# A change to a kernel

A Trainium2 kernel in raw Bass for eight cores. Each change is traced through the code before it is run; then its result is given, and at the end why.

## The inputs

From the reference program:

~~~python
D_MODEL = 2048
BATCH = 1
SEQ = 256
DEPTH = 1
CHUNK = 64
MEM_LEN = 256
Q_BLOCK = 128
TOKEN_BLOCK = 128
EPS = 1e-6
ROPE_THETA = 10000.0
A_WIDTH = D_MODEL // 2
A_HEADS = 8
A_HEAD_DIM = A_WIDTH // A_HEADS
IDX_HEADS = 16
IDX_DIM = 64
TOP_K_MAX = 256
POOL_WIDTH = D_MODEL // 4
POOL_WINDOWS = (2, 4, 8, 16)
POOL_GROUP = POOL_WIDTH // 4
M_WIDTH = D_MODEL // 4
M_HEADS = 4
M_HEAD_DIM = M_WIDTH // M_HEADS
IN_SPLITS = (A_WIDTH, A_WIDTH, A_WIDTH, IDX_HEADS * IDX_DIM, IDX_DIM, IDX_HEADS, POOL_WIDTH, M_WIDTH)
IN_WIDTH = 3 * A_WIDTH + IDX_HEADS * IDX_DIM + IDX_DIM + IDX_HEADS + POOL_WIDTH + M_WIDTH
MIX_WIDTH = A_WIDTH + POOL_WIDTH + M_WIDTH
PEER_HEADS = 8
N_KEYS = 128
N_EXPERTS = N_KEYS * N_KEYS
PEER_TOPK = 16
PEER_KEY_DIM = 256
kernel_name = 'hybrid_dsa_pool_mem_peer_block'
_drawn_inputs = setup_inputs
def setup_inputs(seed: int = 0) -> dict:
    key = jax.random.key(seed)
    ks = jax.random.split(key, 20)
    f32 = jnp.float32
    def nrm(k, shape, scale):
        return jax.random.normal(k, shape, f32) * scale
    def gain(k, shape):
        return 1.0 + 0.02 * jax.random.normal(k, shape, f32)
    L = DEPTH
    return {
        'x': jax.random.normal(ks[0], (BATCH, SEQ, D_MODEL), f32),
        'mem': jax.random.normal(ks[1], (BATCH, MEM_LEN, D_MODEL), f32),
        'attn_norm_gain': gain(ks[2], (L, D_MODEL)),
        'w_in': nrm(ks[3], (L, D_MODEL, IN_WIDTH), D_MODEL ** -0.5),
        'q_norm_gain': gain(ks[4], (L, A_HEAD_DIM)),
        'k_norm_gain': gain(ks[5], (L, A_HEAD_DIM)),
        'pool_w': nrm(ks[6], (L, len(POOL_WINDOWS), POOL_GROUP, POOL_GROUP), POOL_GROUP ** -0.5),
        'pool_scale': gain(ks[7], (L, POOL_WIDTH)),
        'mem_norm_gain': gain(ks[8], (L, D_MODEL)),
        'w_mem_kv': nrm(ks[9], (L, D_MODEL, 2 * M_WIDTH), D_MODEL ** -0.5),
        'mq_norm_gain': gain(ks[10], (L, M_HEAD_DIM)),
        'mk_norm_gain': gain(ks[11], (L, M_HEAD_DIM)),
        'w_out': nrm(ks[12], (L, MIX_WIDTH, D_MODEL), MIX_WIDTH ** -0.5),
        'ffn_norm_gain': gain(ks[13], (L, D_MODEL)),
        'peer_w_q': nrm(ks[14], (L, D_MODEL, PEER_HEADS * PEER_KEY_DIM), D_MODEL ** -0.5),
        'peer_sub_keys_1': nrm(ks[15], (L, N_KEYS, PEER_KEY_DIM // 2), (PEER_KEY_DIM // 2) ** -0.5),
        'peer_sub_keys_2': nrm(ks[16], (L, N_KEYS, PEER_KEY_DIM // 2), (PEER_KEY_DIM // 2) ** -0.5),
        'peer_u': nrm(ks[17], (L, N_EXPERTS, D_MODEL), D_MODEL ** -0.5),
        'peer_v': nrm(ks[18], (L, N_EXPERTS, D_MODEL), 0.5),
    }
def setup_inputs(seed=0):
    import zlib
    import numpy as np
    out = dict(_drawn_inputs(seed))
    spreads = {}
    factors = {'q_norm_gain': 14.053,
     'k_norm_gain': 11.666,
     'mem_norm_gain': 6.411,
     'mq_norm_gain': 6.713,
     'mk_norm_gain': 7.367,
     'pool_scale': 8.0,
     'ffn_norm_gain': 5.012}
    for name, (base, spread) in spreads.items():
        noise = np.random.default_rng([zlib.crc32(name.encode()), seed]).standard_normal(out[name].shape)
        drawn = base * np.exp(spread * noise) if base else spread * noise
        out[name] = jnp.asarray(drawn.astype(out[name].dtype))
    for name, factor in factors.items():
        out[name] = (out[name] * factor).astype(out[name].dtype)
    return out
~~~

## The kernel

This version passes the check below. Parts that the changes do not touch are left out, as marked.

~~~python
from contextlib import ExitStack
import concourse.bass as bass
from concourse import mybir
import numpy as np
F32 = mybir.dt.float32
F32R = mybir.dt.float32r
U32 = mybir.dt.uint32
ALU = mybir.AluOpType
ACT = mybir.ActivationFunctionType
AX_X = mybir.AxisListType.X
CORES = 8
P = 128
D = 2048
S = 256
T = S // CORES
J = P // T
SB = S // P
KT = D // P
C = D // J
HALF = C // 2
EPS = 1e-6
A_HEADS, M_HEADS, IDX_HEADS, DH = 8, 4, 16, 128
POOL_WINDOWS = (2, 4, 8, 16)
PEER_HEADS, N_KEYS, TOPK = 8, 128, 16
N_EXPERTS = N_KEYS * N_KEYS
GROUPS = PEER_HEADS // J
PICKS = GROUPS * TOPK
ENGINES, MOVED, ROOM = 16, 2, 3
SHARED = (8, 4)
NOWHERE = 65536.0
SEL_W = T + J * T
KI_W = 64 + IDX_HEADS
ATT_TOPK = 64
ATT_SCALE = 128.0 ** -0.5
IDX_SCALE = 64.0 ** -0.5
NOT_ADMISSIBLE = -1e38
TAKEN = -3e38
MASKED = -1e30
EARLY = [("gain_a", KT)]
SEL = [("sel", SEL_W)]
LATE = [("gain_m", KT), ("adm", S // 64), ("rope_k", SB * 2 * 64), ("rope_q", 2 * 64),
        ("iota", TOPK), ("pool_w", J * P), ("keys", 2 * N_KEYS), ("lower_engines", ENGINES + 1), ("pad_late", 11)]
SPREAD = [("head_gain", 4 * DH), ("pool_scale", P), ("resid", C), ("ident", P)]
WIDTH = dict(EARLY + SEL + LATE + SPREAD)
FIRST, N_EARLY, N_CONST = {}, 0, 0
for _name, _w in EARLY + SEL + LATE + SPREAD:
    FIRST[_name] = N_CONST
    N_CONST += _w
N_EARLY = FIRST["sel"]
N_LATE, N_SPREAD = FIRST["sel"] + SEL_W, FIRST["head_gain"]
UNITS = []
for _i in range(8):
    UNITS += [("k", _i), ("o1", 2 * _i), ("o1", 2 * _i + 1)]
UNITS += [("o2", _i) for _i in range(3)] + [("km", 0)] + [("o2", _i) for _i in range(3, 8)] + [("km", 1)]
UNITS += [("v", _i) for _i in range(8)]
UNITS += [("wo", _i) for _i in range(2)] + [("km", 2)] + [("wo", _i) for _i in range(2, 5)] + [("km", 3)] + [("wo", _i) for _i in range(5, 12)]
UNITS += [("vm", _i) for _i in range(4)] + [("wo", _i) for _i in range(12, KT)]
UNITS += [(f"wq{_g}", _i) for _g in range(GROUPS) for _i in range(8)]
N_WEIGHTS = len(UNITS)
UNITS += [(f"u{_g}", _i) for _g in range(GROUPS) for _i in range(TOPK)]
V1_TILES = [("v1", _i) for _i in range(MOVED, 10)] + [("moved", _i) for _i in range(ROOM)] + [("v1", _i) for _i in range(10, TOPK)]
UNITS += [("v0", _i) for _i in range(TOPK)] + V1_TILES
AT = {u: n for n, u in enumerate(UNITS)}
IS_U = [u[0] in ("u0", "u1") for u in UNITS]
PE_COUNT = [sum(not x for x in IS_U[:n + 1]) for n in range(len(UNITS))]
U_COUNT = [sum(IS_U[:n + 1]) for n in range(len(UNITS))]
UNIT = 2048
SLOTS = 10
EXTRA_BEFORE = {AT["km", 1]: ["ownT", "kz", "kT"], AT["v", 0]: ["x_rows0", "x_rows1"],
                AT["vm", 0]: ["mem_rows0", "mem_rows1"]}
EXTRA = [x for n in sorted(EXTRA_BEFORE) for x in EXTRA_BEFORE[n]]
SLOT_OF, FREED, LOADS = [], [], []
NOT_GATHERED = [SLOTS + EXTRA.index(x) for x in ("mem_rows0", "mem_rows1")]
def _assign_slots():
    free = [(i, None) for i in range(SLOTS)]
    done = 0
    for n in range(len(UNITS)):
        if n >= N_WEIGHTS:
            free = [x for x in free if x[0] not in NOT_GATHERED]
        while not free:
            free += [(SLOTS + EXTRA.index(x), x) for x in EXTRA_BEFORE.get(done, [])]
            if n < N_WEIGHTS or SLOT_OF[done] not in NOT_GATHERED:
                free.append((SLOT_OF[done], done))
            done += 1
        at, freed = free.pop(0)
        SLOT_OF.append(at)
        FREED.append(freed)
        LOADS.append(sum(SLOT_OF[m] == at for m in range(n + 1) if (m < N_WEIGHTS) == (n < N_WEIGHTS)))
_assign_slots()
def build(nc, a, out):
    with ExitStack() as ctx:
        def sb(name, shape, dt=F32):
            return ctx.enter_context(nc.sbuf_tensor(name, shape, dt))[tuple(slice(None) for _ in shape)]
        def sem(name):
            return ctx.enter_context(nc.semaphore(name))
        ring = sb("ring", [P, SLOTS, UNIT])
        x_rows = sb("x_rows", [P, SB, D])
        mem_rows = sb("mem_rows", [P, SB, D])
        with ExitStack() as split:
            def sb_split(name, shape):
                return split.enter_context(nc.sbuf_tensor(name, shape, F32R))[tuple(slice(None) for _ in shape)]
# ... lines 102 to 117 left out
        def const(name):
            return cst[:, FIRST[name]:FIRST[name] + WIDTH[name]]
# ... lines 120 to 127 left out
        keys = const("keys").rearrange("p (w n) -> p w n", w=2)
        iota, pool_scale, resid, lower_engines = const("iota"), const("pool_scale"), const("resid"), const("lower_engines")
        x_own, x_junk = x_rows[:, SB - 1, :], mem_rows[:, 0, :]
        mem_junk = tmp[:, :, :].rearrange("p a n -> p (a n)")
# ... lines 132 to 185 left out
        def routing(g):
            r = region_r[:, g, :]
            at = [0]
            def take(n):
                at[0] += n
                return r[:, at[0] - n:at[0]]
            return {
# ... lines 193 to 199 left out
                "ab_f": take(32).rearrange("p (w k) -> p w k", w=2),
                "sel": take(512).rearrange("p (w k m) -> p w k m", w=2, k=TOPK),
                "i12": take(32).rearrange("p (w k) -> p w k", w=2),
                "e": take(16).bitcast(U32), "g": take(16), "sum": take(1), "inv": take(1),
                "h": take(16), "act": take(16), "w": take(16),
            }
        routed = [routing(g) for g in range(GROUPS)]
        spread_w = [spare_b[:, 512 * (g + 1):512 * (g + 2)].rearrange("p (k t) -> p k t", k=TOPK) for g in range(GROUPS)]
        listed = mem_rows[:, :, :].rearrange("p b d -> p (b d)")
        numbers, place_of = kiz[:, :, :].rearrange("p b f -> p (b f)"), fold[:, 0:PICKS]
# ... lines 210 to 216 left out
        def cols(g):
            return slice(TOPK * (GROUPS - 1 - g), TOPK * (GROUPS - g))
        def shares(g):
            return slice(SHARED[0] * g, SHARED[0] * g + SHARED[g])
        qcs_flat, kidup_flat = qcs[:, :, :, :].rearrange("p n g f -> p (n g f)"), kidup[:, :, :].rearrange("p b f -> p (b f)")
        at_share = [qcs_flat[:, 128 * g:128 * g + SHARED[g] * TOPK].rearrange("p (s k) -> p s k", s=SHARED[g]) for g in range(GROUPS)]
        at_value = [kidup_flat[:, 128 * g:128 * g + SHARED[g] * TOPK].rearrange("p (s k) -> p s k", s=SHARED[g]) for g in range(GROUPS)]
        to_tile = [score[:, :].rearrange("p (s k) -> p s k", s=SHARED[0]),
                   kiT[:, 0:SHARED[1] * TOPK].rearrange("p (s k) -> p s k", s=SHARED[1])]
        to_row = [tmp[:, 0, :].rearrange("p (s r) -> p s r", s=SHARED[0]), tmp[:, 1, 0:SHARED[1] * P].rearrange("p (s r) -> p s r", s=SHARED[1])]
        to_token = [region_b[:, 1024 * i:1024 * (i + 1)] for i in range(2)]
        result = own1
        w_ki_flat = w_ki[:, :, :].rearrange("p k n -> p (k n)")
        to_place = w_ki_flat[:, 0:MOVED * ROOM * P].rearrange("p (m c r) -> p m c r", m=MOVED, c=ROOM)
        spread_moved = w_ki_flat[:, 768:768 + ROOM * T].rearrange("p (c t) -> p c t", c=ROOM)
        tiny = w_ki_flat[:, 864:]
        n_bounds = ENGINES + 1
        dropped, step_up, spare_rows, most, least = (tiny[:, i:i + 1] for i in range(5))
        excess, bounds, bounds_u = tiny[:, 16:16 + n_bounds], tiny[:, 40:40 + n_bounds], tiny[:, 64:64 + n_bounds].bitcast(U32)
        per_engine, even = tiny[:, 88:88 + ENGINES], tiny[:, 104:104 + n_bounds]
        is_below = tiny[:, 128:128 + MOVED * ENGINES].rearrange("p (m e) -> p m e", m=MOVED)
        bound_below = tiny[:, 160:160 + MOVED * ENGINES].rearrange("p (m e) -> p m e", m=MOVED)
        on_engine, first_of, nth, half, later_tile, in_tile, upper, target = (tiny[:, 192 + MOVED * i:192 + MOVED * (i + 1)] for i in range(8))
        tile_target = tiny[:, 208:208 + MOVED * ROOM].rearrange("p (m c) -> p m c", m=MOVED)
        moved_row, unfilled = tiny[:, 216:216 + MOVED], tiny[:, 220:220 + ROOM]
        half_row, half_at = tiny[:, 228:230].bitcast(U32), tiny[:, 232:234]
        moved_expert = tiny[:, 224:224 + ROOM].bitcast(U32)
        acc = ctx.enter_context(nc.psum_tensor("acc", [P, 4 * 512], F32))
        bank = [acc[:, i * 512:(i + 1) * 512] for i in range(4)]
        bank += [ctx.enter_context(nc.psum_tensor(f"bank{i}", [P, 512], F32))[:, :] for i in range(4, 8)]
# ... lines 247 to 282 left out
        gelu_done, act_ready = sem("gelu_done"), sem("act_ready")
        iotas_done, list_psum, list_evac, v_marked = (sem(x) for x in ("iotas_done", "list_psum", "list_evac", "v_marked"))
        to_token_ready, to_token_used, shared_psum = (sem(x) for x in ("to_token_ready", "to_token_used", "shared_psum"))
        balance_ready, balance_psum = sem("balance_ready"), sem("balance_psum")
        last_half_in, half_summed = sem("last_half_in"), sem("half_summed")
        result_done, out_done = sem("result_done"), sem("out_done")
        dve_step = sem("dve_step")
# ... lines 290 to 297 left out
        def slot(n):
            return place[SLOT_OF[n]]
        def slot_free(engine, n):
            m = FREED[n]
            if m in last_use:
                engine.wait_ge(*last_use[m])
            elif m is not None and IS_U[m]:
                engine.wait_ge(u_used, U_COUNT[m])
            elif m is not None:
                engine.wait_ge(pe_used, PE_COUNT[m])
        def unit_there(engine, n):
            filled = slot_in if n < N_WEIGHTS else gathered
            engine.wait_ge(filled[SLOT_OF[n]], 16 * LOADS[n])
        def quad(j):
            return slice(j * T, (j + 1) * T)
# ... lines 313 to 327 left out
                    sp.wait_ge(score_psum, 1)
                    sp.wait_ge(qm_ssq_done, 1)
                    sp.dma_start(late_rows[:, 0:C + P], a["gain_f"]).then_inc(rows_in, 16)
                if n in (5, 6):
                    b = n - 5
                    if b == 0:
                        sp.wait_ge(ssq_done, SB)
                    sp.dma_start(mem_rows[:, b, :], a["mem"][b * P:(b + 1) * P, :]).then_inc(mem_in[b], 16)
            sp.wait_ge(result_done, 2)
            sp.dma_start(out[:, HALF:C], result[:, HALF:C]).then_inc(out_done, 16)
            sp.wait_ge(out_done, 32)
        @block.gpsimd
        def _(pool):
            pool.iota(score[:, 0:P], [[1, P]], base=0, channel_multiplier=-1, allow_small_or_imprecise_dtypes=True).then_inc(iotas_done, 1)
            pool.wait_ge(h_done, 1)
            pool.iota(numbers, [[1, P]], base=0, channel_multiplier=0, allow_small_or_imprecise_dtypes=True)
            pool.iota(place_of, [[P, PICKS]], base=0, channel_multiplier=1, allow_small_or_imprecise_dtypes=True).then_inc(iotas_done, 1)
            for g in range(GROUPS):
                pool.wait_ge(experts_ready, g + 1)
                for k in range(TOPK):
                    n = AT[f"u{g}", k]
                    slot_free(pool, n)
                    pool.indirect_dma_start(
                        out=slot(n), out_offset=None, in_=a["u"],
                        in_offset=bass.IndirectOffsetOnAxis(ap=routed[g]["e"][:, k:k + 1], axis=0),
                    ).then_inc(gathered[SLOT_OF[n]], 16)
            def gather_v(n, row):
                slot_free(pool, n)
                pool.indirect_dma_start(
                    out=slot(n), out_offset=None, in_=a["v"],
                    in_offset=bass.IndirectOffsetOnAxis(ap=row, axis=0),
                    bounds_check=N_EXPERTS - 1, oob_is_err=False,
                ).then_inc(gathered[SLOT_OF[n]], 16)
            pool.wait_ge(v_marked, 1)
            for k in range(TOPK):
                at = cols(0).start + k
                gather_v(AT["v0", k], v_expert[:, at:at + 1])
            pool.wait_ge(v_marked, 2)
            for name, k in V1_TILES[:-1]:
                at = cols(1).start + k
                gather_v(AT[name, k], moved_expert[:, k:k + 1] if name == "moved" else v_expert[:, at:at + 1])
            n = AT[V1_TILES[-1]]
            slot_free(pool, n)
            for h in range(2):
                pool.indirect_dma_start(
                    out=slot(n)[:, h * D // 2:(h + 1) * D // 2], out_offset=None, in_=a["v"].rearrange("n (h d) -> (n h) d", h=2),
                    in_offset=bass.IndirectOffsetOnAxis(ap=half_row[:, h:h + 1], axis=0),
                    bounds_check=2 * N_EXPERTS - 1, oob_is_err=False,
                ).then_inc(last_half_in if h else gathered[SLOT_OF[n]], 16)
        @block.tensor
        def _(pe):
            mm, tr = nc.tensor.matmul, nc.tensor.transpose
            def used(ins):
                ins.then_inc(pe_used, 1)
            def transpose_x():
                for m in range(8):
                    b, k0 = m // 4, 4 * (m % 4)
                    if m % 4 == 0:
                        pe.wait_ge(x_in[b], 16)
                    if m >= 4:
                        pe.wait_ge(xt_evac, m - 3)
                    for i in range(4):
                        ins = tr(bank[4 + m % 4][:, i * P:(i + 1) * P], x_rows[:, b, (k0 + i) * P:(k0 + i + 1) * P], ident)
                    ins.then_inc(xt_psum, 1)
            def transpose_mem(batches):
                for m in batches:
                    b, k0 = m % 2, 4 * (m // 2)
                    if m < 2:
                        pe.wait_ge(mem_in[b], 16)
                    else:
                        pe.wait_ge(mt_evac, m - 1)
                    for i in range(4):
                        ins = tr(bank[6 + m % 2][:, i * P:(i + 1) * P], mem_rows[:, b, (k0 + i) * P:(k0 + i + 1) * P], ident)
                    ins.then_inc(mt_psum, 1)
            def keys_unit(i):
                for kt in (2 * i, 2 * i + 1):
                    pe.wait_ge(w_lo_done, kt + 1)
                    for b in range(SB):
                        rows = slice(b * P, (b + 1) * P)
                        for x, w in ((XT_hi, w_hi), (XT_hi, w_lo), (XT_lo, w_hi)):
                            for half in range(2):
                                ins = mm(bank[2 * b + half], x[:, kt, rows], w[:, kt % 2, half * 512:(half + 1) * 512],
                                         start=kt == 0 and x is XT_hi and w is w_hi, stop=kt == KT - 1 and x is XT_lo)
                    if kt % 2 == 0:
                        ins.then_inc(keys_used, 1)
                used(ins)
            def own1_unit(kt):
                n = AT["o1", kt]
                unit_there(pe, n)
                for j in range(J):
                    ins = mm(bank[4][quad(j), :], ownT[:, kt, 0:T], slot(n)[:, j * 512:(j + 1) * 512],
                             start=kt == 0, stop=kt == KT - 1)
                used(ins)
# ... lines 421 to 435 left out
            def mem_keys_unit(i):
                n = AT["km", i]
                if i == 0:
                    pe.wait_ge(k_evac, 4)
                    pe.wait_ge(mt_evac, 8)
                unit_there(pe, n)
                w = slot(n).rearrange("p (k n) -> p k n", k=4)
                for kk in range(4):
                    kt = 4 * i + kk
                    for b in range(SB):
                        ins = mm(bank[b], memT[:, kt, b * P:(b + 1) * P], w[:, kk, :], start=kt == 0, stop=kt == KT - 1)
                used(ins)
# ... lines 448 to 451 left out
            for j in range(J):
                ins = mm(bank[4][quad(j), :], sel[:, 0:T], x_own[:, j * C:(j + 1) * C], start=True, stop=True)
            ins.then_inc(own_psum, 1)
            keys_unit(0)
            pe.wait_ge(sel_done, 1)
            for m in range(6):
                if m >= 2:
                    pe.wait_ge(own_evac, m - 1)
                for i, k in enumerate(range(3 * m, min(3 * m + 3, KT))):
                    ins = mm(bank[6 + m % 2][:, i * SEL_W:(i + 1) * SEL_W], x_own[:, k * P:(k + 1) * P], sel_r, start=True, stop=True)
                ins.then_inc(own_psum, 1)
            pe.wait_ge(wki_lo_done, 1)
# ... lines 464 to 471 left out
            for i in range(1, 8):
# ... lines 473 to 475 left out
                if i == 1:
                    pe.wait_ge(ki_evac, 1)
                    for b in range(SB):
                        ins = mm(bank[5][:, S + b * 64:S + (b + 1) * 64], score[:, b * P:(b + 1) * P], fold, start=True, stop=True)
                    ins.then_inc(ki_psum, 1)
                    pe.wait_ge(rows_in, 32)
                    mm(bank[6], spread, head_gain_rows, start=True, stop=True)
                    mm(bank[7][:, 0:P], spread, pool_scale_rows, start=True, stop=True).then_inc(gains_psum, 1)
                if i == 2:
                    pe.wait_ge(ki_roped, 1)
# ... lines 486 to 508 left out
            for hh in range(2):
                for c in range(2):
                    ins = mm(bank[6 + hh][:, c * S:(c + 1) * S], qiT[64 * hh:64 * hh + 64, c, :], kiT[64 * hh:64 * hh + 64, :],
                             start=True, stop=True)
            ins.then_inc(idx_psum, 1)
            own2_unit(4)
# ... lines 515 to 534 left out
            for g in range(2):
                for j in range(J):
                    ins = mm(bank[6][quad(j), g * S:(g + 1) * S], qT[:, g, quad(j)], kT[:, 4 * g + j, :], start=True, stop=True)
            ins.then_inc(logit_psum, 1)
            for i in range(5, 8):
# ... lines 540 to 551 left out
            for m in range(8):
                if m == 1:
                    pe.wait_ge(own2T_evac, 2)
                    pe.wait_ge(late_in, 16)
                    for j in range(J):
                        ins = mm(bank[7][quad(j), 2 * P:3 * P], dT[:, quad(j)], pool_w[:, j, :], start=True, stop=True)
                    ins.then_inc(pool_psum, 1)
                    pe.wait_ge(mix_pool, 1)
# ... lines 560 to 567 left out
            def values_unit(i):
                n = AT["v", i]
                unit_there(pe, n)
                pe.wait_ge(ctx_evac, i + 1)
                w = slot(n).rearrange("p (k n) -> p k n", k=2)
                for kk in range(2):
                    kt = 2 * i + kk
                    for g in range(2):
                        for j in range(J):
                            ins = mm(bank[2 + g][quad(j), 0:P], ctxT[:, kt, g * P + j * T:g * P + (j + 1) * T],
                                     w[:, kk, (4 * g + j) * P:(4 * g + j + 1) * P], start=kt == 0, stop=kt == KT - 1)
                used(ins)
            for i in range(8):
                values_unit(i)
            def out_unit(kt):
                n = AT["wo", kt]
                unit_there(pe, n)
                for j in range(J):
                    ins = mm(bank[5][quad(j), :], mixT[:, kt, :], slot(n)[:, j * C:(j + 1) * C], start=kt == 0, stop=kt == KT - 1)
                used(ins)
# ... lines 588 to 607 left out
            for j in range(J):
                ins = mm(bank[6][quad(j), 0:S], qmT[:, quad(j)], kmT[:, j, :], start=True, stop=True)
            ins.then_inc(logit_psum, 1)
            for kt in range(10, 3 * J):
# ... lines 612 to 638 left out
            pe.wait_ge(ctxm_evac, 4)
            mm(bank[7], late_spread, gain_f_rows, start=True, stop=True).then_inc(gains_psum, 1)
            pe.wait_ge(mix_ready, 3)
            tr(bank[6][:, 0:P], mix[:, 3, :], ident).then_inc(mix_t, 1)
# ... lines 643 to 645 left out
            pe.wait_ge(h_ssq_done, 1)
            mm(bank[6][:, 0:1], tmask4[:, :, :].rearrange("p j t -> p (j t)"), h_ssq, start=True, stop=True).then_inc(h_sum, 1)
            pe.wait_ge(hn_done, 1)
            for c in range(J):
# ... lines 650 to 652 left out
            for g in range(GROUPS):
# ... lines 654 to 657 left out
                    for kk in range(2):
                        kt = 2 * i + kk
                        for j in range(J):
                            ins = mm(bank[4][quad(j), 0:2 * P] if g == 0 else bank[6][quad(j), 0:2 * P],
                                     hnT[:, kt % J, T * (kt // J):T * (kt // J + 1)],
                                     w[:, kk, j * 2 * P:(j + 1) * 2 * P], start=kt == 0, stop=kt == KT - 1)
                    used(ins)
                r = routed[g]
                pe.wait_ge(pq_evac, g + 1)
                for w in range(2):
                    ins = tr(bank[7][:, w * P:(w + 1) * P], r["qz"][:, w * P:(w + 1) * P], ident)
                ins.then_inc(pq_t, 1)
                pe.wait_ge(pqT_evac, g + 1)
                for w in range(2):
                    ins = mm(bank[7][:, 2 * P + w * P:2 * P + (w + 1) * P], r["qT"][:, w, :], keys[:, w, :], start=True, stop=True)
                ins.then_inc(pkey_psum, 1)
                if g == 0:
                    for j in range(J):
                        if j == 0:
                            pe.wait_ge(masks_done, 1)
                        ins = mm(bank[j], rep[:, j, :, :].rearrange("p r t -> p (r t)"), hn, start=True, stop=True)
                    ins.then_inc(hrep_psum, 1)
                if g + 1 < GROUPS:
                    pe.wait_ge(pkey_evac, g + 1)
            pe.wait_ge(experts_ready, GROUPS)
            for m in range(8):
                if m >= 3:
                    pe.wait_ge(list_evac, m - 2)
                for i in range(4):
                    at = 4 * m + i
                    ins = tr(bank[(4, 6, 7)[m % 3]][:, i * P:(i + 1) * P], expert[:, at:at + 1].to_broadcast([P, P]), ident)
                ins.then_inc(list_psum, 1)
            pe.wait_ge(list_evac, 8)
            for s in range(SHARED[0]):
                pe.wait_ge(to_token_ready, s + 1)
                mm(bank[4], to_row[0][:, s, :], to_token[s % 2][:, 512:1024], start=s == 0, stop=s == SHARED[0] - 1)
                mm(bank[6], to_row[0][:, s, :], to_token[s % 2][:, 0:512], start=s == 0, stop=False).then_inc(to_token_used, 1)
            pe.wait_ge(balance_ready, 1)
            mm(bank[7][:, 0:n_bounds], dropped.to_broadcast([P, P]), lower_engines, start=True, stop=True).then_inc(balance_psum, 1)
            pe.wait_ge(balance_ready, 2)
            for c in range(ROOM):
                for m in range(MOVED):
                    ins = mm(bank[7][:, 32 + c:33 + c], to_place[:, m, c, :], moved_row[:, m:m + 1], start=m == 0, stop=m == MOVED - 1)
            ins.then_inc(balance_psum, 1)
            sums = [bank[5], bank[4]]
            def tile_half(h, n, weights, last=False):
                for c in range(J):
                    at = h * D // 2 + c * HALF
                    ins = mm(sums[h][quad(c), 0:HALF], weights, slot(n)[:, at:at + HALF], start=False, stop=last)
                return ins
            def gathered_tile(n, weights):
                unit_there(pe, n)
                tile_half(0, n, weights)
                used(tile_half(1, n, weights))
            pe.wait_ge(act_ready, 1)
            for h in range(2):
                for c in range(J):
                    q = 2 * h + c // 2
                    mm(sums[h][quad(c), 0:HALF], ident[:, quad(q)], h_res[:, c % 2 * HALF:(c % 2 + 1) * HALF], start=True, stop=False)
            for k in range(TOPK):
                gathered_tile(AT["v0", k], spread_w[0][:, k, :])
                if k == 11:
                    for s in range(SHARED[1]):
                        pe.wait_ge(to_token_ready, SHARED[0] + s + 1)
                        ins = mm(bank[6], to_row[1][:, s, :], to_token[s // 2][:, s % 2 * 512:(s % 2 + 1) * 512],
                                 start=False, stop=s == SHARED[1] - 1)
                    ins.then_inc(shared_psum, 1)
            pe.wait_ge(act_ready, 2)
            for c in range(ROOM):
                for m in range(MOVED):
                    ins = mm(bank[7][:, 64 + c * T:64 + (c + 1) * T], to_place[:, m, c, :], spread_w[1][:, m, :], start=m == 0, stop=m == MOVED - 1)
            ins.then_inc(balance_psum, 1)
            pe.wait_ge(balance_ready, 3)
            for name, k in V1_TILES[:-1]:
                gathered_tile(AT[name, k], spread_moved[:, k, :] if name == "moved" else spread_w[1][:, k, :])
            name, k = V1_TILES[-1]
            n = AT[name, k]
            unit_there(pe, n)
            tile_half(0, n, spread_w[1][:, k, :], last=True).then_inc(half_summed, 1)
            pe.wait_ge(last_half_in, 16)
            tile_half(1, n, spread_w[1][:, k, :], last=True).then_inc(half_summed, 1)
        @block.scalar
        def _(act):
            def run(dst, src, function, **more):
                return nc.scalar.activation(dst, src, function, **more)
            def row_squares(rows, arrived, first, scratch):
                for b in range(SB):
                    act.wait_ge(arrived[b], 16)
                    if first + b:
                        act.wait_ge(ssq_done, first + b)
                    run(scratch, rows[:, b, :], ACT.Square, accum_out=ssq[:, first + b:first + b + 1]).then_inc(ssq_done, 1)
            def row_std(first):
                act.wait_ge(var_done, first // SB + 1)
                run(rstd[:, first:first + SB], var[:, first:first + SB], ACT.Sqrt).then_inc(std_done, 1)
            def split_keys_unit(i):
                n = AT["k", i]
                unit_there(act, n)
                for kk in range(2):
                    if i and kk == 0:
                        act.wait_ge(keys_used, i)
                    if i and kk == 1:
                        act.wait_ge(pe_used, PE_COUNT[AT["k", i - 1]])
                    run(w_hi[:, kk, :], slot(n)[:, kk * 1024:(kk + 1) * 1024], ACT.Copy).then_inc(w_hi_done, 1)
            def evac_mem(m):
                b, k0 = m % 2, 4 * (m // 2)
                act.wait_ge(mt_psum, m + 1)
                act.wait_ge(mt_evac, m)
                for i in range(4):
                    ins = run(memT[:, k0 + i, b * P:(b + 1) * P], bank[6 + m % 2][:, i * P:(i + 1) * P], ACT.Copy,
                              scale=gain_m[:, k0 + i:k0 + i + 1])
                ins.then_inc(mt_evac, 1)
            act.dma_start(cst[:, 0:N_EARLY], a["c_early"]).then_inc(const_in, 16)
# ... lines 770 to 854 left out
            def sums_evac(m):
                act.wait_ge(ctx_psum, m + 1)
                act.wait_ge(ctx_evac, m)
                for i in range(2):
                    k = 2 * m + i
                    ins = run(ctxT[:, k, :], bank[6 + m % 2][:, i * S:(i + 1) * S], ACT.Copy, scale=gain_a[:, k:k + 1])
                ins.then_inc(ctx_evac, 1)
# ... lines 862 to 923 left out
            for g in range(GROUPS):
                act.wait_ge(u_used, TOPK * (g + 1))
                run(routed[g]["act"], routed[g]["h"], ACT.Gelu).then_inc(gelu_done, 1)
            act.wait_ge(half_summed, 1)
# ... lines 928 to 931 left out
        def _(dve):
            steps = [0]
            tt, ts, stt, red = nc.vector.tensor_tensor, nc.vector.tensor_scalar, nc.vector.scalar_tensor_tensor, nc.vector.tensor_reduce
            def link(ins):
                steps[0] += 1
                ins.then_inc(dve_step, 1)
                dve.wait_ge(dve_step, steps[0])
            def variance(dst, sums, n):
                return ts(dst, sums, 1.0 / n, EPS, ALU.mult, ALU.add)
            def row_rstd(first):
                cols = slice(first, first + SB)
                dve.wait_ge(ssq_done, first + SB)
                variance(var[:, cols], ssq[:, cols], D).then_inc(var_done, 1)
                dve.wait_ge(std_done, first // SB + 1)
                nc.vector.reciprocal(rstd[:, cols], rstd[:, cols]).then_inc(rstd_done, 1)
                dve.wait_ge(rstd_done, first // SB + 1)
            def evac_mem(m):
                b, k0 = m % 2, 4 * (m // 2)
                dve.wait_ge(mt_psum, m + 1)
                if m:
                    dve.wait_ge(mt_evac, m)
                tt(memT[:, k0:k0 + 4, b * P:(b + 1) * P], bank[6 + m % 2].rearrange("p (k s) -> p k s", k=4),
                   gain_m[:, k0:k0 + 4].unsqueeze(2).to_broadcast([P, 4, P]), ALU.mult).then_inc(mt_evac, 1)
            def split_keys_unit(i):
                n = AT["k", i]
                for kk in range(2):
                    dve.wait_ge(w_hi_done, 2 * i + kk + 1)
                    tt(w_lo[:, kk, :], slot(n)[:, kk * 1024:(kk + 1) * 1024], w_hi[:, kk, :], ALU.subtract).then_inc(w_lo_done, 1)
            def rope(dst, z, cos, sin, heads, half, tA, tB):
                step_a = tt(tA, z, cos, ALU.mult)
                link(tt(tB, z, sin, ALU.mult))
                a3, b3, d3 = (v.rearrange("p (h g f) -> p h g f", g=2, f=half) for v in (tA_flat[0], tB_flat[0], dst))
                tt(d3[:, :, 0, :], a3[:, :, 0, :], b3[:, :, 1, :], ALU.subtract)
                return tt(d3[:, :, 1, :], a3[:, :, 1, :], b3[:, :, 0, :], ALU.add)
# ... lines 966 to 1085 left out
            def sums_evac(m):
                dve.wait_ge(ctx_psum, m + 1)
                if m:
                    dve.wait_ge(ctx_evac, m)
                tt(ctxT[:, 2 * m:2 * m + 2, :], bank[6 + m % 2].rearrange("p (k s) -> p k s", k=2),
                   gain_a[:, 2 * m:2 * m + 2].unsqueeze(2).to_broadcast([P, 2, S]), ALU.mult).then_inc(ctx_evac, 1)
# ... lines 1092 to 1126 left out
            def best_eight(lists, half):
                cols = slice(8 * half, 8 * half + 8)
                for values, best, where in lists:
                    ins = nc.vector.max(best[:, cols], values)
                link(ins)
                for values, best, where in lists:
                    ins = nc.vector.max_index(where[:, cols], best[:, cols], values)
                link(ins)
                if half == 0:
                    for values, best, where in lists:
                        ins = nc.vector.match_replace(values, best[:, cols], values, TAKEN)
                    link(ins)
            def route(g):
                r = routed[g]
                dve.wait_ge(pkey_evac, g + 1)
                lists = [(r["score"][:, w, :], r["best"][:, w, :], r["where"][:, w, :]) for w in range(2)]
                for half in range(2):
                    best_eight(lists, half)
                link(tt(r["cand"].rearrange("p (a c) -> p a c", a=TOPK), r["best"][:, 0, :].unsqueeze(2).to_broadcast([P, TOPK, TOPK]),
                        r["best"][:, 1, :].unsqueeze(1).to_broadcast([P, TOPK, TOPK]), ALU.add))
                nc.vector.tensor_copy(r["where_f"], r["where"])
                for half in range(2):
                    best_eight([(r["cand"], r["pick"], r["at"])], half)
                nc.vector.tensor_single_scalar(r["ab"][:, 0, :], r["at"], 4, ALU.logical_shift_right)
                link(nc.vector.tensor_single_scalar(r["ab"][:, 1, :], r["at"], 15, ALU.bitwise_and))
                link(nc.vector.tensor_copy(r["ab_f"], r["ab"]))
                link(tt(r["sel"].rearrange("p w k m -> p (w k) m"), r["ab_f"].rearrange("p w k -> p (w k)").unsqueeze(2).to_broadcast([P, 2 * TOPK, TOPK]),
                        iota.unsqueeze(1).to_broadcast([P, 2 * TOPK, TOPK]), ALU.is_equal))
                link(tt(r["sel"], r["sel"], r["where_f"].unsqueeze(2).to_broadcast([P, 2, TOPK, TOPK]), ALU.mult))
                link(red(r["i12"], r["sel"], AX_X, ALU.add))
                stt(expert[:, cols(g)], r["i12"][:, 0, :], float(N_KEYS), r["i12"][:, 1, :], ALU.mult, ALU.add)
                stt(r["e"], r["i12"][:, 0, :], float(N_KEYS), r["i12"][:, 1, :], ALU.mult, ALU.add).then_inc(experts_ready, 1)
                ts(r["g"], r["pick"], r["pick"][:, 0:1], None, ALU.subtract).then_inc(pick_shift, 1)
            def dots(g, first, end):
                for k in range(first, end):
                    n = AT[f"u{g}", k]
                    unit_there(dve, n)
                    stt(slot(n), slot(n), 1.0, acc[:, :], ALU.mult, ALU.mult, accum_out=routed[g]["h"][:, k:k + 1]).then_inc(u_used, 1)
            def find_last(g):
                for half in range(2):
                    at = slice(cols(g).start + 8 * half, cols(g).start + 8 * half + 8)
                    ins = nc.vector.max_index(found[:, at], expert[:, at], listed[:, 0:P * cols(g).stop])
                link(ins)
            def mark_shared():
# ... lines 1171 to 1178 left out
                for g in range(GROUPS):
                    ins = ts(skipped[:, cols(g)], rank[:, cols(g)], best_rank[:, 8 * g + SHARED[g] - 1:8 * g + SHARED[g]], None, ALU.is_ge)
                link(ins)
                stt(v_expert, skipped, NOWHERE, expert, ALU.mult, ALU.add).then_inc(v_marked, 1)
                ts(kept, skipped, -1.0, 1.0, ALU.mult, ALU.add)
                for g in range(GROUPS):
                    ins = tt(at_share[g], rank[:, cols(g)].unsqueeze(1).to_broadcast([P, SHARED[g], TOPK]),
                             best_rank[:, 8 * g:8 * g + SHARED[g]].unsqueeze(2).to_broadcast([P, SHARED[g], TOPK]), ALU.is_equal)
                link(ins)
                for g in range(GROUPS):
                    ins = tt(at_value[g], at_share[g], later[:, cols(g)].unsqueeze(1).to_broadcast([P, SHARED[g], TOPK]), ALU.mult)
                link(ins)
                for g in range(GROUPS):
# ... lines 1192 to 1198 left out
                for g in range(GROUPS):
                    n = to_tile[g].shape[2]
                    tt(to_tile[g], numbers[:, 0:n].unsqueeze(1).to_broadcast([P, SHARED[g], n]),
                       owner_tile[:, shares(g)].unsqueeze(2).to_broadcast([P, SHARED[g], n]), ALU.is_equal)
                    ins = tt(to_row[g], numbers.unsqueeze(1).to_broadcast([P, SHARED[g], P]),
                             owner_row[:, shares(g)].unsqueeze(2).to_broadcast([P, SHARED[g], P]), ALU.is_equal)
                link(ins)
            def weights(g):
                r = routed[g]
                dve.wait_ge(pick_exp, g + 1)
                link(nc.vector.reciprocal(r["inv"], r["sum"]))
                dve.wait_ge(gelu_done, g + 1)
                link(stt(r["w"], r["act"], r["inv"], r["g"], ALU.mult, ALU.mult))
                link(tt(at_value[g], at_share[g], r["w"].unsqueeze(1).to_broadcast([P, SHARED[g], TOPK]), ALU.mult))
                link(red(shared_w[:, shares(g)], at_value[g], AX_X, ALU.add))
                link(tt(r["w"], r["w"], kept[:, cols(g)], ALU.mult))
                tt(spread_w[g], tmask[:, :].unsqueeze(1).to_broadcast([P, TOPK, T]), r["w"].unsqueeze(2).to_broadcast([P, TOPK, T]), ALU.mult)
                link(tt(to_row[g], to_row[g], shared_w[:, shares(g)].unsqueeze(2).to_broadcast([P, SHARED[g], P]), ALU.mult))
            def spread_share(g, s):
                n = to_tile[g].shape[2]
                at = to_token[s % 2] if g == 0 else to_token[s // 2][:, s % 2 * 512:(s % 2 + 1) * 512]
                if g == 0 and s >= 2:
                    dve.wait_ge(to_token_used, s - 1)
                if g == 1 and s % 2 == 0:
                    dve.wait_ge(to_token_used, SHARED[0])
                tt(at.rearrange("p (k t) -> p k t", k=n), to_tile[g][:, s, :].unsqueeze(2).to_broadcast([P, n, T]),
                   tmask[:, :].unsqueeze(1).to_broadcast([P, n, T]), ALU.mult).then_inc(to_token_ready, 1)
            def add_shared(g):
                if g == 0:
                    dve.wait_ge(to_token_used, SHARED[0])
                else:
                    dve.wait_ge(shared_psum, 1)
                tt(spread_w[g], spread_w[g], bank[4 if g == 0 else 6].rearrange("p (k t) -> p k t", k=TOPK), ALU.add).then_inc(act_ready, 1)
            def count_dropped():
                unmoved = slice(cols(1).start + MOVED, cols(0).stop)
                link(red(dropped, skipped[:, unmoved], AX_X, ALU.add))
                ts(moved_row, skipped[:, 0:MOVED], NOWHERE, 1.0, ALU.mult, ALU.add)
                at = cols(1).start + V1_TILES[-1][1]
                for h in range(2):
                    link(ts(half_at[:, h:h + 1], skipped[:, at:at + 1], 2 * NOWHERE, float(h), ALU.mult, ALU.add))
                    link(stt(half_row[:, h:h + 1], expert[:, at:at + 1], 2.0, half_at[:, h:h + 1], ALU.mult, ALU.add))
                ts(even, numbers[:, 0:n_bounds], float(MOVED * P // ENGINES), None, ALU.mult).then_inc(balance_ready, 1)
            def place_moved():
                dve.wait_ge(balance_psum, 1)
                link(ts(step_up, bank[7][:, ENGINES:n_bounds], -1.0 / ENGINES, None, ALU.mult))
                link(stt(excess, numbers[:, 0:n_bounds], step_up, bank[7][:, 0:n_bounds], ALU.mult, ALU.add))
                link(tt(per_engine, excess[:, 1:n_bounds], excess[:, 0:ENGINES], ALU.subtract))
                red(most, per_engine, AX_X, ALU.max)
                link(red(least, per_engine, AX_X, ALU.min))
                ts(most, most, 1.0 / 7.5, 1.0, ALU.mult, ALU.max)
                link(ts(least, least, -1.0 / 15.0, None, ALU.mult))
                link(tt(spare_rows, most, least, ALU.max))
                link(nc.vector.reciprocal(spare_rows, spare_rows))
                link(stt(bounds_u, excess, spare_rows, even, ALU.mult, ALU.add))
                link(nc.vector.tensor_copy(bounds, bounds_u))
                number = place_of[:, 0:MOVED]
                link(tt(is_below, bounds[:, 1:n_bounds].unsqueeze(1).to_broadcast([P, MOVED, ENGINES]),
                        number.unsqueeze(2).to_broadcast([P, MOVED, ENGINES]), ALU.is_le))
                red(on_engine, is_below, AX_X, ALU.add)
                link(tt(bound_below, is_below, bounds[:, 1:n_bounds].unsqueeze(1).to_broadcast([P, MOVED, ENGINES]), ALU.mult))
                link(red(first_of, bound_below, AX_X, ALU.max))
                link(tt(nth, number, first_of, ALU.subtract))
                ts(half, on_engine, 7.5, 32.0, ALU.is_ge, ALU.mult)
                ts(later_tile, nth, 7.5, 8.0, ALU.is_ge, ALU.mult)
                link(ts(in_tile, nth, 15.5, 8.0, ALU.is_ge, ALU.mult))
                stt(target, on_engine, 4.0, half, ALU.mult, ALU.add)
                link(tt(later_tile, later_tile, in_tile, ALU.add))
                link(tt(in_tile, nth, later_tile, ALU.subtract))
                link(ts(upper, in_tile, 3.5, 28.0, ALU.is_ge, ALU.mult))
                link(tt(target, target, in_tile, ALU.add))
                link(tt(target, target, upper, ALU.add))
                link(stt(target, later_tile, float(P // 8), target, ALU.mult, ALU.add))
                for c in range(ROOM):
                    ins = ts(tile_target[:, :, c], target, -float(P * c), None, ALU.add)
                link(ins)
                tt(moved_row, moved_row, expert[:, 0:MOVED], ALU.add)
                tt(to_place.rearrange("p m c r -> p (m c) r"), numbers.unsqueeze(1).to_broadcast([P, MOVED * ROOM, P]),
                   tile_target.rearrange("p m c -> p (m c)").unsqueeze(2).to_broadcast([P, MOVED * ROOM, P]), ALU.is_equal).then_inc(balance_ready, 1)
            def name_moved():
                dve.wait_ge(balance_psum, 2)
                link(ts(unfilled, bank[7][:, 32:32 + ROOM], 0.5, NOWHERE, ALU.is_lt, ALU.mult))
                stt(moved_expert, bank[7][:, 32:32 + ROOM], -1.0, unfilled, ALU.add, ALU.add).then_inc(v_marked, 1)
            route(0)
            dve.wait_ge(hrep_psum, 1)
            dots(0, 0, 4)
            route(1)
            dots(0, 4, 8)
            dve.wait_ge(list_evac, 4)
            find_last(1)
            dots(0, 8, 10)
            dve.wait_ge(list_evac, 8)
            find_last(0)
            dots(0, 10, 12)
            mark_shared()
            dots(0, 12, TOPK)
            weights(0)
            for s in range(SHARED[0]):
                spread_share(0, s)
                dots(1, s, s + 1)
            add_shared(0)
            count_dropped()
            dots(1, SHARED[0], SHARED[0] + 1)
            place_moved()
            dots(1, SHARED[0] + 1, SHARED[0] + 2)
            name_moved()
            dots(1, SHARED[0] + 2, TOPK)
            weights(1)
            for s in range(SHARED[1]):
                spread_share(1, s)
            add_shared(1)
            dve.wait_ge(balance_psum, 3)
            nc.vector.tensor_copy(spread_moved.rearrange("p c t -> p (c t)"), bank[7][:, 64:64 + ROOM * T]).then_inc(balance_ready, 1)
            dve.wait_ge(half_summed, 2)
            dve.wait_ge(result_done, 1)
            nc.vector.tensor_copy(result[:, HALF:C], bank[4][:, 0:HALF]).then_inc(result_done, 1)
def constants():
    pos = np.arange(S, dtype=np.float32)
    def rope(half):
        inv = (np.float32(10000.0) ** (-np.arange(half, dtype=np.float32) / np.float32(half))).astype(np.float32)
        ang = (pos[:, None] * inv[None, :]).astype(np.float32)
        return np.stack([np.cos(ang), np.sin(ang)], axis=1).astype(np.float32)
    pool = np.zeros((J, S, S), np.float32)
    for g, w in enumerate(POOL_WINDOWS):
        for t in range(S):
            lo = max(t + 1 - w, 0)
            pool[g, lo:t + 1, t] = np.float32(1.0) / np.float32(t + 1 - lo)
            pool[g, t, t] -= 1.0
    eye = np.eye(S, dtype=np.float32)
    rope_a = rope(64)
    row = np.arange(P)
    engine = 8 * (row >> 6) + ((row >> 2) & 7)
    def by_rows(x):
        return x.reshape(SB, P, -1).transpose(1, 0, 2).reshape(P, -1)
    cores = []
    for c in range(CORES):
        order = np.argsort(np.arange(S) // 64 <= c * T // 64, kind="stable")
        own = slice(c * T, (c + 1) * T)
        sel = np.concatenate([eye[:, own]] + [pool[g][:, own] for g in range(J)], axis=1)[order]
        sel = sel[(SB - 1) * P:]
        adm = np.where(order[::64] // 64 <= c * T // 64, 0.0, NOT_ADMISSIBLE).astype(np.float32)
        cores.append({
            "sel": sel, "adm": np.tile(adm, (P, 1)),
            "rope_k": by_rows(rope_a[order]), "order": order, "rope_q": np.tile(rope_a[own].reshape(T, -1), (J, 1)),
            "pad_late": np.zeros((P, 11), np.float32),
            "lower_engines": (engine[:, None] < np.arange(ENGINES + 1)[None, :]).astype(np.float32),
            "iota": np.tile(np.arange(TOPK, dtype=np.float32), (P, 1)),
        })
    return cores
def weight_units(w_in, w_mem, w_out, w_q):
    q, k, v, qi, ki, wi, pu, qm = np.split(w_in, np.cumsum([1024, 1024, 1024, 1024, 64, 16, 512])[:7], axis=1)
    def tiles(w):
        return w.reshape(KT, P, -1)
    def blocks(w, n):
        return tiles(w).reshape(KT, P, J, n)
# ... lines 1353 to 1355 left out
    def pack(t):
        n = UNIT // t.shape[2]
        return t.reshape(KT // n, n, P, -1).transpose(0, 2, 1, 3).reshape(KT // n, P, UNIT)
# ... lines 1359 to 1362 left out
def kernel(**inputs):
# ... lines 1364 to 1368 left out
    def by_k(g):
        return g.reshape(KT, P).T
    spread = np.repeat(np.eye(J, dtype=np.float32), T, axis=1)
    rows_of = {
        "head_gain": np.tile(np.concatenate([x[g][0] for g in ("q_norm_gain", "k_norm_gain", "mq_norm_gain", "mk_norm_gain")]), (J, 1)),
# ... lines 1374 to 1393 left out
    aps = {n: nc.dram_tensor(f"in_{n}", v.shape, F32, kind="ExternalInput").ap() for n, v in maps[0].items()}
    out = nc.dram_tensor("out_h", (P, C), F32, kind="ExternalOutput").ap()
# ... lines 1396 to 1400 left out
~~~

## The check

Each version is built for the chip and then run in the instruction-level simulator with its race detector on. The run must end, and the outputs must be finite and agree with the reference within bounds. A version can fail by a data race, a semaphore race, a deadlock, NaN or inf, wrong values, a read of memory that it has not written, or a refusal by the build. The simulator fills memory that was never written with NaN and refuses most reads of bytes that still belong to an earlier tile. The race detector takes semaphore waits and drains, with what follows from them, as order. Queue order serves between TensorE's matmuls and transposes, except in the row-tile case below; on another engine it does not order a compute instruction's write after an earlier compute instruction's read, whatever the distance. It also counts as data races, when nothing orders them, two engines on one PSUM bank and 32-partition quadrant, reads included; two matmuls from different row tiles of one tiling mode into one bank and quadrant; and two Pool instructions in which different Q7 cores both read or both write the same 16 partitions, the cores being counted from each operand's start partition. A wait on an engine's compute instruction covers its earlier compute instructions. Most reads of SBUF or PSUM bytes last written under another tensor's name are refused, padding included.

## Change 1, to the kernel above

~~~diff
--- before.py
+++ after.py
@@ -58,6 +58,7 @@
 UNITS += [(f"wq{_g}", _i) for _g in range(GROUPS) for _i in range(8)]
 N_WEIGHTS = len(UNITS)
 UNITS += [(f"u{_g}", _i) for _g in range(GROUPS) for _i in range(TOPK)]
+PLACED_AT = 3
 V1_TILES = [("v1", _i) for _i in range(MOVED, 10)] + [("moved", _i) for _i in range(ROOM)] + [("v1", _i) for _i in range(10, TOPK)]
 UNITS += [("v0", _i) for _i in range(TOPK)] + V1_TILES
 AT = {u: n for n, u in enumerate(UNITS)}
@@ -362,8 +363,9 @@
             for k in range(TOPK):
                 at = cols(0).start + k
                 gather_v(AT["v0", k], v_expert[:, at:at + 1])
-            pool.wait_ge(v_marked, 2)
             for name, k in V1_TILES[:-1]:
+                if (name, k) == ("moved", 0):
+                    pool.wait_ge(v_marked, 2)
                 at = cols(1).start + k
                 gather_v(AT[name, k], moved_expert[:, k:k + 1] if name == "moved" else v_expert[:, at:at + 1])
             n = AT[V1_TILES[-1]]
@@ -692,13 +694,6 @@
                 pe.wait_ge(to_token_ready, s + 1)
                 mm(bank[4], to_row[0][:, s, :], to_token[s % 2][:, 512:1024], start=s == 0, stop=s == SHARED[0] - 1)
                 mm(bank[6], to_row[0][:, s, :], to_token[s % 2][:, 0:512], start=s == 0, stop=False).then_inc(to_token_used, 1)
-            pe.wait_ge(balance_ready, 1)
-            mm(bank[7][:, 0:n_bounds], dropped.to_broadcast([P, P]), lower_engines, start=True, stop=True).then_inc(balance_psum, 1)
-            pe.wait_ge(balance_ready, 2)
-            for c in range(ROOM):
-                for m in range(MOVED):
-                    ins = mm(bank[7][:, 32 + c:33 + c], to_place[:, m, c, :], moved_row[:, m:m + 1], start=m == 0, stop=m == MOVED - 1)
-            ins.then_inc(balance_psum, 1)
             sums = [bank[5], bank[4]]
             def tile_half(h, n, weights, last=False):
                 for c in range(J):
@@ -722,13 +717,22 @@
                         ins = mm(bank[6], to_row[1][:, s, :], to_token[s // 2][:, s % 2 * 512:(s % 2 + 1) * 512],
                                  start=False, stop=s == SHARED[1] - 1)
                     ins.then_inc(shared_psum, 1)
+                    pe.wait_ge(balance_ready, 1)
+                    mm(bank[7][:, 0:n_bounds], dropped.to_broadcast([P, P]), lower_engines, start=True, stop=True).then_inc(balance_psum, 1)
             pe.wait_ge(act_ready, 2)
-            for c in range(ROOM):
-                for m in range(MOVED):
-                    ins = mm(bank[7][:, 64 + c * T:64 + (c + 1) * T], to_place[:, m, c, :], spread_w[1][:, m, :], start=m == 0, stop=m == MOVED - 1)
-            ins.then_inc(balance_psum, 1)
-            pe.wait_ge(balance_ready, 3)
             for name, k in V1_TILES[:-1]:
+                if (name, k) == V1_TILES[PLACED_AT]:
+                    pe.wait_ge(balance_ready, 2)
+                    for c in range(ROOM):
+                        for m in range(MOVED):
+                            ins = mm(bank[7][:, 32 + c:33 + c], to_place[:, m, c, :], moved_row[:, m:m + 1], start=m == 0, stop=m == MOVED - 1)
+                    ins.then_inc(balance_psum, 1)
+                    for c in range(ROOM):
+                        for m in range(MOVED):
+                            ins = mm(bank[7][:, 64 + c * T:64 + (c + 1) * T], to_place[:, m, c, :], spread_w[1][:, m, :], start=m == 0, stop=m == MOVED - 1)
+                    ins.then_inc(balance_psum, 1)
+                if (name, k) == ("moved", 0):
+                    pe.wait_ge(balance_ready, 3)
                 gathered_tile(AT[name, k], spread_moved[:, k, :] if name == "moved" else spread_w[1][:, k, :])
             name, k = V1_TILES[-1]
             n = AT[name, k]
@@ -1275,7 +1279,7 @@
                 tt(to_place.rearrange("p m c r -> p (m c) r"), numbers.unsqueeze(1).to_broadcast([P, MOVED * ROOM, P]),
                    tile_target.rearrange("p m c -> p (m c)").unsqueeze(2).to_broadcast([P, MOVED * ROOM, P]), ALU.is_equal).then_inc(balance_ready, 1)
             def name_moved():
-                dve.wait_ge(balance_psum, 2)
+                dve.wait_ge(balance_psum, 3)
                 link(ts(unfilled, bank[7][:, 32:32 + ROOM], 0.5, NOWHERE, ALU.is_lt, ALU.mult))
                 stt(moved_expert, bank[7][:, 32:32 + ROOM], -1.0, unfilled, ALU.add, ALU.add).then_inc(v_marked, 1)
             route(0)
@@ -1296,16 +1300,14 @@
                 spread_share(0, s)
                 dots(1, s, s + 1)
             add_shared(0)
+            dots(1, SHARED[0], TOPK)
             count_dropped()
-            dots(1, SHARED[0], SHARED[0] + 1)
-            place_moved()
-            dots(1, SHARED[0] + 1, SHARED[0] + 2)
-            name_moved()
-            dots(1, SHARED[0] + 2, TOPK)
             weights(1)
             for s in range(SHARED[1]):
                 spread_share(1, s)
             add_shared(1)
+            place_moved()
+            name_moved()
             dve.wait_ge(balance_psum, 3)
             nc.vector.tensor_copy(spread_moved.rearrange("p c t -> p (c t)"), bank[7][:, 64:64 + ROOM * T]).then_inc(balance_ready, 1)
             dve.wait_ge(half_summed, 2)
~~~

### Trace

1. The hunks in order.
- `PLACED_AT = 3` is new; `UNITS`, `V1_TILES` and the slot assignment keep their contents.
- Pool: `pool.wait_ge(v_marked, 2)` moves from before the V1 loop to just before ("moved", 0).
- PE: the `balance_psum` 1 and 2 blocks (bank 7 columns 0:17 and 32:35) leave the place before the sums.
- PE: block 1 goes after the `shared_psum` increment at k == 11. Blocks 2 and 3 (columns 32:35, 64:160) go before V1_TILES[3]; the `balance_ready` 3 wait goes before ("moved", 0).
- `name_moved` waits for `balance_psum` 3 instead of 2.
- DVE: `dots(1, 8..15)` runs in one piece, then `count_dropped`, `weights(1)`, the shares, `add_shared(1)`, `place_moved`, `name_moved` and the copy.

2. `PLACED_AT`. V1_TILES is v1 2..9 (8 tiles), moved 0..2, v1 10..15, which makes 17 tiles. Index 3 is ("v1", 5), and ("moved", 0) is index 8. Both tests in the loop over `V1_TILES[:-1]` hit exactly once, 3 before 8. `GROUPS` is 2 and `TOPK` 16, so `V1_TILES[-1]` stays ("v1", 15), which `count_dropped` also uses.

3. Pool wait. What did the earlier position protect? v1 2..9 read `v_expert[:, at:at+1]`, written once by `stt(v_expert, ...).then_inc(v_marked, 1)`, and `v_marked` 1 is awaited before v0. `moved_expert` is written by the `stt` that brings the second `v_marked`, awaited before moved 0. `half_row` for the last tile comes from `count_dropped`, which precedes `name_moved` on DVE with links; the last gather comes after the ("moved", 0) trip, so it is still covered. Only DVE increments `v_marked`, in mark_shared and then in name_moved, so no other increment can meet the wait.

4. Slots. There are 10 ring slots plus 7 extras, less the 2 mem_rows, so 15 rotate in the gather phase. Counting from u0 0: v0 0 is unit 32 and is freed by unit 17 (u1 1); v0 14 by unit 31 (u1 15); v0 15 by v0 0; V1 index j by unit j+33, which is v0 j+1 for j up to 14. Index 7 (v1 9) waits for v0 8, moved 0 for v0 9, and index 16 for V1 index 1. PE calls `used` in this same order, so `PE_COUNT` still matches. Gathering v1 2..9 earlier is guarded by `slot_free`, not by `v_marked`.

5. Could the waits form a cycle? Follow DVE. `dots(1, 8..15)` needs the u1 gathers; these wait for `experts_ready` 2 (from route(1), earlier) and for older dots. `count_dropped` needs nothing new and gives `balance_ready` 1. `weights(1)` waits for `gelu_done` 2, which needs `u_used` 32, reached. `spread_share(1, s)` waits for `to_token_used` 8, which PE gave before the sums. It raises `to_token_ready` to 12.

PE: `act_ready` 1 came from `add_shared(0)`. v0 0..11 need gathers after `v_marked` 1 and dots. At k == 11 PE waits for `to_token_ready` 9..12, gives `shared_psum`, and then waits for `balance_ready` 1, which precedes those shares on DVE. Block 1 gives `balance_psum` 1.

DVE: `add_shared(1)` passes on `shared_psum` 1 and gives `act_ready` 2. `place_moved` passes on `balance_psum` 1 and gives `balance_ready` 2. PE finishes v0 12..15, passes `act_ready` 2, runs V1 indices 0, 1, 2, whose gathers no longer need `v_marked` 2, then passes `balance_ready` 2 and gives `balance_psum` 2 and 3. `name_moved` passes, gives `v_marked` 2, and the copy gives `balance_ready` 3. PE, after indices 3..7, passes 3 and waits for moved 0, which Pool can gather by then. The old Pool wait with this PE order would have closed a cycle at index 0; the moved wait opens it.

6. Bank 7 collisions. Previous use: the list transposes in banks 4, 6, 7, closed by `pe.wait_ge(list_evac, 8)`. Block 1 writes at k == 11; the DVE readers `step_up` and `excess` wait for `balance_psum` 1. PE's next bank 7 write waits for `balance_ready` 2, raised by the `to_place` tt after those linked reads. Blocks 2 and 3 now run back to back, so a DVE read after only `balance_psum` 2 could meet block 3 in the same bank. `name_moved` waits for 3, and nothing writes bank 7 afterwards. Meanwhile the gathered tiles write banks 5 and 4. `add_shared(1)` reads bank 6, whose last matmul carried `shared_psum`.

7. Written bits. Each column group in blocks 2 and 3 is start at m == 0, accumulate at m == 1, and finished before the next start. The Trainium skill's PSUM page says that `first_mm` clears the bits over a whole bank and quadrants but leaves data; block 3's starts thus keep columns 32:35. The open groups are in other banks: 4 and 5 for the sums, and at k == 11 bank 6 has just been stopped. All these matmuls contract over 128 partitions, so no row tiles differ.

8. Does the sums' initialisation start too early now that PE no longer waits for `balance_ready` 2 first? Bank 4's last reader is `add_shared(0)`, which raises `act_ready` 1 itself; PE waits for that. `h_res` and the earlier bank 5 contents precede `hn_done`, which PE waits for before `hrep_psum`; the exact bank 5 evacuation is in left-out lines, but it feeds hn.

9. DVE read-after-write within the new order. `moved_row` and `even` are unlinked in `count_dropped`. Between them and their readers lie the linked reciprocal in `weights(1)` and more, and a wait on a later DVE step covers earlier ones. `dropped` is linked before `balance_ready` 1 goes up, so block 1 on PE reads a finished value. `place_moved`'s internal links are unchanged. Its unlinked `tt(moved_row, ...)` precedes the `to_place` tt that increments, so PE's `balance_ready` 2 covers both.

10. Lifetimes, since `place_moved` runs later. It reads `numbers` (kiz), `place_of` (fold), `expert` and the `tiny` fields. `weights(1)` and the shares write routed fields, `at_value` (kidup), `shared_w`, `to_row` (tmp), `spread_w[1]` and region_b. `to_place` occupies w_ki_flat 0:768, `spread_moved` 768:864, `tiny` from 864: disjoint. Nothing printed in this stretch writes numbers, fold or expert. The gather slots had all been overwritten by u tiles already, so v1's earlier gathers claim no new memory.

11. Values. `spread_w[1][:, 0:2, :]` is read by block 3 after `act_ready` 2, hence with the shared addition, as before. The order of accumulation into `sums` is unchanged. `spread_moved` is written before `balance_ready` 3, and moved 0 is the first reader. Skipped rows keep old slot contents under zero weights, as the `kept` product provides.

12. Weighing. No fault follows from the printed lines. The riskiest new access is `name_moved` reading bank 7 beside blocks 2 and 3; `dve.wait_ge(balance_psum, 3)` closes it. The next risk, a Pool/PE/DVE cycle, is opened by placing the `v_marked` 2 wait at ("moved", 0). The forecast is that the version passes; the remaining doubt is in left-out lines about buffer aliases.

Verdict before the run: it passes the check (chance of passing: 90 in 100).

### Result

The version passed the check. It also gave the right result on a Trainium2 chip.

## Why change 1 passed

A near version failed with a data race:

~~~text
PsumBankConflict: PSUM bank conflict (core 0): DVE READ(bank7) and the earlier PE WRITE(bank7) both use PSUM bank 7, partitions 0-31, and nothing orders them: the earlier instruction is PE instruction #1357 and engine DVE is only synchronized with PE instructions through #1351.
Prior Instruction I-2078 :  PE Matmult out=[dt.float32@bank7_set+128:[[512, 128], [1, 32]]] in=[dt.float32@region_b_set+3104:[[4096, 128], [1, 32]], dt.float32@w_ki_set+640:[[1280, 128], [1, 128]]] start_tensor_calc=False stop_tensor_calc=True tile_size=(128, 128) tile_position=(0, 0)  update:S[balance_psum]++1
[cut]
~~~

From that version to this one:

~~~diff
--- before.py
+++ after.py
@@ -1280,5 +1280,5 @@
                    tile_target.rearrange("p m c -> p (m c)").unsqueeze(2).to_broadcast([P, MOVED * ROOM, P]), ALU.is_equal).then_inc(balance_ready, 1)
             def name_moved():
-                dve.wait_ge(balance_psum, 2)
+                dve.wait_ge(balance_psum, 3)
                 link(ts(unfilled, bank[7][:, 32:32 + ROOM], 0.5, NOWHERE, ALU.is_lt, ALU.mult))
                 stt(moved_expert, bank[7][:, 32:32 + ROOM], -1.0, unfilled, ALU.add, ALU.add).then_inc(v_marked, 1)
~~~

After the change, PE issues the placement matmuls (bank 7, columns 32:35) and the `spread_w[1]` matmuls (columns 64:160) back to back; both groups end in `ins.then_inc(balance_psum, 1)`. The easiest place to break was `name_moved`, which reads columns 32:35 on DVE. `dve.wait_ge(balance_psum, 3)` puts that read after both groups, and PE writes bank 7 no more.

The near version waited for 2. Its message names the pair's earlier side: a PE write at `bank7_set+128`, width 32, with `w_ki_set+640`, which is the last `to_place` matmul (m = 1, c = 2) of the second group and raises `balance_psum`. DVE was ordered only through #1351, six matmuls before #1357, so the whole second group was unordered. The DVE read is likely that of `unfilled`.

Columns are disjoint, yet the rule is by bank and 32-partition quadrant. The check states it, and the Trainium skill's PSUM page measures the collision on silicon. In the kernel before the change the wait for 2 sufficed: the second group stood behind `pe.wait_ge(act_ready, 2)`, which DVE raised only after `name_moved`.

Deadlock is avoided because Pool waits for `v_marked` 2 only at ("moved", 0).

The trace in hindsight. The forecast was right. Step 6 decided it: it said that a read after only `balance_psum` 2 "could meet block 3 in the same bank", which is exactly the near version's message. Step 5 closed the other real risk, the cycle among Pool, PE and DVE. The recount agrees: 17 V1 tiles, 15 rotating slots, index 7 freed by v0 8, `to_token_ready` 12, `w_ki` bounds 768 and 864. Step 8 rested on left-out lines for the evacuation of bank 5, and step 10 on printed lines only for writers of `numbers` and `fold`; the pass settles both for the simulator, and the chip's right result supports it there.

To carry over. When two PE groups that write one PSUM bank are made adjacent, check that each reader on another engine waits for the last group that can be in flight, even if it reads only the first group's columns.
